# A change to a kernel

A Trainium2 kernel in raw Bass. Each change is traced through the code before it is run; then its result is given, and at the end why.

## The inputs

From the reference program:

~~~python
D_MODEL = 1024
BATCH = 1
SEQ = 256
DEPTH = 2
GRID_W = 64
EPS = 1e-6
Q_BLOCK = 128
ROPE_THETA = 10000.0
NEG_INF = -1e30
N_GROUPS = 4
GROUP_WIDTH = D_MODEL // N_GROUPS
MIX_WIDTH = N_GROUPS * GROUP_WIDTH
D_FF = 256 * ((8 * D_MODEL // 3 + 255) // 256)
NA_HEAD_DIM = 64
NA_HEADS = GROUP_WIDTH // NA_HEAD_DIM
NA_KH = 8
NA_KW = 16
MLA_HEADS = 4
MLA_V = GROUP_WIDTH // MLA_HEADS
MLA_NOPE = 64
MLA_ROPE = 32
MLA_Q_RANK = D_MODEL // 4
MLA_KV_RANK = D_MODEL // 8
DIFF_HEADS = 4
DIFF_V = GROUP_WIDTH // DIFF_HEADS
DIFF_QK = DIFF_V // 2
GQA_HEADS = 4
GQA_KV_HEADS = 2
GQA_DIM = GROUP_WIDTH // GQA_HEADS
T5_BUCKETS = 32
T5_MAX_DIST = 128
A_IN = 3 * NA_HEADS * NA_HEAD_DIM
B_IN = MLA_Q_RANK + MLA_KV_RANK + MLA_ROPE
C_IN = 3 * DIFF_HEADS * DIFF_V
D_IN = (GQA_HEADS + 2 * GQA_KV_HEADS) * GQA_DIM
IN_WIDTH = A_IN + B_IN + C_IN + D_IN
IN_SPLITS = [A_IN, A_IN + B_IN, A_IN + B_IN + C_IN]
DEPTH_2 = 1
HEAD_DIM = 64
RMS_EPS = 1e-6
NEG_INF_2 = -1e30
MOBA_TOPK = 3
def setup_inputs(seed=0):
    out = dict(first_inputs(seed))
    for name, value in second_inputs(seed + 1).items():
        if name != "x":
            out[name + "_2"] = value
    return out
def setup_inputs(seed=0):
    import zlib
    import numpy as np
    out = dict(_drawn_inputs(seed))
    spreads = {}
    factors = {'na_q_norm': 3.113,
     'na_k_norm': 3.04,
     'mla_q_lat_norm': 3.051,
     'mla_q_norm': 3.572,
     'mla_k_norm': 2.885,
     'diff_q_norm': 4.296,
     'diff_k_norm': 3.743,
     'gqa_q_norm': 3.563,
     'gqa_k_norm': 2.885,
     'ffn2_norm': 2.677,
     'pool_scale_2': 2.994,
     'sink_logits_2': 27.181}
    for name, (base, spread) in spreads.items():
        noise = np.random.default_rng([zlib.crc32(name.encode()), seed]).standard_normal(out[name].shape)
        drawn = base * np.exp(spread * noise) if base else spread * noise
        out[name] = __import__('jax').numpy.asarray(drawn.astype(out[name].dtype))
    for name, factor in factors.items():
        out[name] = (out[name] * factor).astype(out[name].dtype)
    return out
~~~

## The kernel

This version passes the check below. Parts that the changes do not touch are left out, as marked.

~~~python
from contextlib import ExitStack
import concourse.bass as bass
from concourse import mybir
F32 = mybir.dt.float32
F32R = mybir.dt.float32r
BF16 = mybir.dt.bfloat16
ALU = mybir.AluOpType
ACT = mybir.ActivationFunctionType
AX_X = mybir.AxisListType.X
P = 128
S = 256
T = S // P
D = 1024
DC = D // P
L = 2
F = 2816
FB = F // 256
GRID = 64
EPS = 1e-6
NEG = -1e30
A0, B0, C0, D0, W1 = 0, 768, 1184, 1952, 2464
IN_BLOCKS = [(0, 256), (256, 256), (512, 256), (768, 256), (1024, 160),
             (1184, 256), (1440, 256), (1696, 256), (1952, 256), (2208, 256)]
AX_, AZ, BQ, BK, BZ, CQ, CK, CV, CZ, GATE = 0, 512, 1024, 1536, 1792, 2304, 2816, 3328, 3840, 4352
PAX, PBQ, PBK, PBV, PCQ, PCK, PCV = 0, 512, 1024, 1152, 0, 1280, 1792
# ... lines 26 to 29 left out
FFN1_AT, MIX_AT, FFN2_AT = 1, 34, 49
R_NA, R_MLA, R_DIFF, R_GQA, R_LAM, R_LI, R_1LI, NROW = 0, 128, 320, 384, 512, 640, 641, 642
K_FFN1, K_MIX, K_FFN2, K_BETA, K_QLAT, K_KVLAT, K_A, K_C, NCOL = 0, 8, 16, 24, 32, 34, 35, 37, 39
I_ID, I_MC, I_MS, I_GC, I_GS, I_NA, I_MB, I_MM, NCONST = 0, 128, 192, 256, 384, 512, 576, 832, 1088
ORDER = [("proj", 0), ("proj", 1), ("norm", "A"), ("proj", 4), ("prep", "A"), ("proj", 3), ("norm", "latent"),
# ... lines 35 to 45 left out
         ("wout", "D")]
UNITS = [("A", 0, 0), ("A", 1, 0), ("C", 0, 0), ("C", 0, 1), ("B", 0, 0), ("B", 1, 0), ("C", 1, 0), ("C", 1, 1),
         ("D", 0, 0), ("D", 1, 0)]
QKT = {"B": 1, "C": 0, "A": 0, "D": 1}
# ... lines 50 to 57 stand in the diff
          ("tproj", 2), ("tproj", 3), ("tproj", 4), ("turn", "b"),
          ("score", 0), ("tproj", 5), ("soft", 0), ("probs", 0), ("pv", 0), ("score", 1),
# ... lines 60 to 66 left out
TPROJ = [(AX_, PAX), (AX_ + 256, PAX + 256), (BQ, PBQ), (BQ + 256, PBQ + 256), (BK, PBK),
         (CQ, PCQ), (CQ + 256, PCQ + 256), (CK, PCK), (CK + 256, PCK + 256), (CV, PCV), (CV + 256, PCV + 256)]
ZPROJ = [AZ, AZ + 256, BZ, BZ + 256, CZ, CZ + 256]
HEAD = [0, 2, 1, 3]
# ... lines 71 to 73 left out
    for step in order:
# ... lines 75 to 84 left out
        return 1 if step[1] in "ABCD" else 2
    return {"latent": 2, "probs": 2, "pool": 2, "mixpool": 2}.get(step[0], 0)
def build(nc, a):
    with ExitStack() as ctx:
        def sb(name, shape, dt=F32):
            return ctx.enter_context(nc.sbuf_tensor(name, shape, dt))
        def sem(name):
            return ctx.enter_context(nc.semaphore(name))
        x = sb("x", [P, T, D])
        hn = sb("hn", [P, T, D])
        hT_hi = sb("hT_hi", [P, DC, S], F32R)
        hT_lo = sb("hT_lo", [P, DC, S], F32R)
        act_hi = sb("act_hi", [P, 2, 2, S], F32R)
        act_lo = sb("act_lo", [P, 2, 2, S], F32R)
# ... lines 99 to 103 left out
        bias_buf = sb("bias_buf", [P, 3072])
# ... lines 105 to 107 left out
        col = sb("col", [P, NCOL])
        const = sb("const", [P, NCONST])
        stat = sb("stat", [P, 96])
        half = sb("half", [P, 32])
# ... lines 112 to 120 left out
        ident = const[:, I_ID:I_ID + P]
# ... lines 122 to 133 left out
        final_row = hn[:, 0, :]
        square_out = probsT
# ... lines 136 to 138 left out
        acc = ctx.enter_context(nc.psum_tensor("acc", [P, 4, 512], F32))
# ... lines 140 to 144 left out
        raw_in = [sem(f"raw_in{i}") for i in range(RING)]
        hi_set = sem("hi_set")
        lo_set = sem("lo_set")
        slot_begun = sem("slot_begun")
        arrive = sem("arrive")
        layer_open = sem("layer_open")
# ... lines 151 to 175 stand in the diff
        max_set = lsem("max_set")
        exp_set = lsem("exp_set")
        prob_set = lsem("prob_set")
        pv_full = lsem("pv_full")
        y_set = lsem("y_set")
        ynorm_set = lsem("ynorm_set")
        lam_exp, lam_in = lsem("lam_exp"), lsem("lam_in")
        sink_exp = lsem("sink_exp")
        k_twice_set = lsem("k_twice_set")
        merged = lsem("merged")
        FFN_PJ = 2 * FB
        pj1, tr1, pj_end, tr_end = number(ORDER, FFN_PJ, 8, pj_fills, tr_fills)
        FFN2_TR, FFN2_PJ = tr_end, pj_end
        LAYER_TR, LAYER_PJ = tr_end + 4, pj_end + FFN_PJ
        pj2, tr2, _, _ = number(ORDER2, 0, 4, pj_fills, tr_fills)
# ... lines 191 to 196 stand in the diff
            for f in range(max(first, first + n - 2), first + n):
                eng.wait_ge(tr_free[f % 2], f // 2 + 1)
# ... lines 199 to 208 left out
        for step in ORDER2:
            TAIL_WIDTH += {"tproj": [SLOT], "zproj": [SLOT], "merge": [SLOT, SLOT // 2]}.get(step[0], [])
        TAIL_WIDTH += [SLOT] * 4
        layer_steps = []
# ... lines 213 to 220 stand in the diff
                sp.dma_start(slot_view, src).then_inc(raw_in[r % RING], 16)
            def cols(w, l, c0, n=256):
                return w[bass.ds(l, 1), :, bass.ds(c0, n)].rearrange("o (c p) n -> p (o c) n", p=P)
# ... lines 224 to 229 left out
            def ffn(l, base, wg, wu, wd):
                load(colslot(base), cols(wg, l, 0), base, l)
                load(colslot(base + 1), cols(wu, l, 0), base + 1, l)
                with sp.Fori(0, FB // 2) as i:
                    for k in range(2):
                        pos = base + 2 + 3 * k
                        load(colslot(pos), cols(wg, l, i * 512 + (k + 1) * 256), pos, l, i)
                        load(colslot(pos + 1), cols(wu, l, i * 512 + (k + 1) * 256), pos + 1, l, i)
                        load(rowslot(pos + 2), rows(wd, l, i * 512 + k * 256), pos + 2, l, i)
                load(rowslot(base + 32), rows(wd, l, (FB - 1) * 256), base + 32, l)
# ... lines 240 to 274 left out
        def _(pe):
# ... lines 276 to 295 left out
            def product(out, lhs, rhs, first, last, begins=False, **kw):
                ins = pe.matmul(out, lhs[0], rhs[0], start=first, stop=False, **kw)
                if begins:
                    ins.then_inc(slot_begun, 1)
                pe.matmul(out, lhs[0], rhs[1], start=False, stop=False, **kw)
                return pe.matmul(out, lhs[1], rhs[0], start=False, stop=last, **kw)
# ... lines 302 to 305 left out
            def hT(k, a0=0, a1=S):
                return hT_hi[:, k, a0:a1], hT_lo[:, k, a0:a1]
            def gate_up(r, used, l, i=None):
                for w in range(2):
                    wv = slot(r + w, l, i)
                    for c in range(2):
                        if w == 0 and used is not None:
                            pe.wait_ge(pj_free[c], used)
                        for k in range(DC):
                            ins = product(pj[c][:, w, :], wv(k, c * P, (c + 1) * P), hT(k), k == 0, k == DC - 1,
                                          begins=(c == 0 and k == 0))
                        if w == 1:
                            ins.then_inc(pj_full[c], 1)
# ... lines 319 to 332 stand in the diff
                    pe.matmul(acc[:, b, :], zero[:], zero[:].unsqueeze(1).to_broadcast((1, 4, P)),
                              start=True, stop=False, skip_group_check=True)
                wait_tr_done(pe, f0, 4)
                n0 = pj0 // 2
                gate_up(base, n0 if n0 else None, l)
                with pe.Fori(0, FB // 2) as i:
                    for k in range(2):
                        gate_up(base + 2 + 3 * k, i * 2 + (n0 + k + 1), l, i)
                        down(base + 4 + 3 * k, k, i * 2 + (act0 + k + 1), l, i)
                down(base + 32, 0, act0 + FB, l, last=True)
            def token_proj(f, r, l, n):
                bank = begin_pj(f)
                wv = slot(r, l, None, DC, n)
                for t in range(T):
                    for k in range(DC):
                        ins = product(bank[:, t, 0:n], hT(k, t * P, (t + 1) * P), wv(k, 0, n), k == 0, k == DC - 1,
                                      begins=(t + k == 0))
# ... lines 350 to 379 left out
            def pair_blocks(view, c0, n):
                return [[view[:, t, c0 + j * P:c0 + (j + 1) * P] for t in range(T)] for j in range(n)]
# ... lines 382 to 401 stand in the diff
                    kind, k = step
                    if kind == "proj":
                        token_proj(pj1[step], SLOT_OF[step], l, IN_BLOCKS[k][1])
                    elif kind == "latent":
                        pe.wait_ge(prep_set, PREP_SET.index("latent") + 1)
# ... lines 407 to 462 left out
                    elif kind == "pv":
# ... lines 464 to 468 left out
                        def v(h, kt):
                            if m == "B":
                                return v_b[:, kt, h * 64:(h + 1) * 64]
                            c0 = {"A": A0 + 512 + HEAD[h] * 64, "C": C0 + 512 + (hf + 2 * h) * 64,
# ... lines 473 to 475 left out
                    elif kind == "yturn":
                        pe.wait_ge(ynorm_set, YNORM_SET.index(k) + 1)
                        c0 = 256 * "ABCD".index(k)
                        turn_blocks(tr1[step], pair_blocks(hn, c0, 2), P, P)
                    elif kind == "wout":
                        first, last = step == MIX_SLOTS[-4], step == MIX_SLOTS[-1]
                        if first:
                            pe.wait_ge(y_set, len(UNITS))
                        r, f = SLOT_OF[step], tr1[("yturn", k)]
# ... lines 485 to 497 stand in the diff
            def block_T(f, r, rhs, chunks):
                bank = begin_pj(f)
                wv = slot(r, L, None, chunks, 256)
                for j in range(2):
                    for k in range(chunks):
                        ins = product(bank[:, j, :], wv(k, j * P, (j + 1) * P), rhs(k), k == 0, k == chunks - 1,
                                      begins=(j + k == 0))
                ins.then_inc(pj_full[f % 2], 1)
            for step in ORDER2:
# ... lines 507 to 513 left out
                elif kind == "pool":
                    pe.wait_ge(up_in, 32)
# ... lines 516 to 559 left out
                elif kind == "pv":
# ... lines 561 to 566 left out
                    def v(h, kt):
                        c0 = PBV + hf * 64 if m == "b" else PCV + (4 * hf + HEAD[h]) * 64
# ... lines 569 to 578 left out
            for b in range(4):
                wv = slot(r + b, L, None, 2, 1024)
                pe.wait_ge(m_set, b + 1)
# ... lines 582 to 593 stand in the diff
            def round_slot(r, l, i=None, width=None):
                w = width or slot_width(r)
                act.wait_ge(raw_in[r % RING], loads(r, l, i))
                act.wait_ge(slot_begun, number_of(r, l, i))
                act.activation(w_hi[r % RING][:, 0:w], raw[r % RING][:, 0:w], ACT.Copy).then_inc(hi_set, 1)
            def gain_out(f0, gain, pieces=range(4)):
                for m in pieces:
# ... lines 601 to 605 left out
                    ins.then_inc(hx_set, 1)
            def silu(full, before=None):
                if before is not None:
                    act.wait_ge(act_set, before)
                for c in range(2):
                    act.wait_ge(pj_full[c], full)
                act.activation(silu_buf, pj_all[:, :, 0, :], ACT.Silu).then_inc(silu_set, 1)
            def ffn(l, base, pj0, act0, f0, gain):
                gain_out(f0, gain)
                n0 = pj0 // 2
                look_ahead(base, l)
                look_ahead(base + 1, l)
                silu(n0 + 1, act0 if act0 else None)
                with act.Fori(0, FB // 2) as i:
                    for k in range(2):
                        look_ahead(base + 2 + 3 * k, l, i)
                        look_ahead(base + 3 + 3 * k, l, i)
                        silu(i * 2 + (n0 + k + 2), i * 2 + (act0 + k + 1))
                        look_ahead(base + 4 + 3 * k, l, i)
                look_ahead(base + 32, l)
# ... lines 626 to 632 left out
            def squares(name):
# ... lines 634 to 651 left out
                else:
                    if name == "B":
                        wait_evac([pj1[("latent_up", 0)] + j for j in range(4)])
                        act.wait_ge(krope_set, 1)
                        src = qk_b
                    elif name == "yC":
                        act.wait_ge(y_set, max(u for u, m in enumerate(UNITS) if m[0] == "C") + 1)
# ... lines 659 to 665 left out
                    act.wait_ge(ms_set, last)
                    ins = act.activation(scratch[:, 0:n].rearrange("p (t n) -> p t n", t=T), src, ACT.Square)
                ins.then_inc(sq_set, 1)
            def exps(u, nk, src, scale):
                act.wait_ge(max_set, u + 1)
                for h in range(4):
                    ins = act.activation(probs[u % 2][:, h, 0:nk * P], src[:, h, 0:nk * P], ACT.Exp,
                                         bias=smx[:, u % 2, h:h + 1], scale=scale,
                                         accum_out=ssum[:, u % 2, h:h + 1])
                ins.then_inc(exp_set, 1)
            def probs_out(u, f0, nh, nk):
                for m in range(2):
                    wait_tr_full(act, f0 + m)
# ... lines 679 to 684 stand in the diff
                        rpb = a["na_rpb"]
                        src = bass.AP(tensor=rpb.tensor, offset=((l * 4 + HEAD[h]) * 15 + 5 - r) * 31 + 15,
# ... lines 687 to 709 stand in the diff
                for step in ORDER:
                    kind, k = step
                    if kind == "proj":
                        c0, w = IN_BLOCKS[k]
# ... lines 714 to 716 left out
                        act.activation(proj[:, :, c0:c0 + w], pj[f % 2][:, :, 0:w], ACT.Copy).then_inc(pj_free[f % 2], 1)
                    elif kind == "latent":
                        f0 = tr1[step]
                        for m in range(2):
# ... lines 721 to 726 left out
                            ins.then_inc(hx_set, 1)
# ... lines 728 to 751 left out
                    elif kind == "score":
                        m = UNITS[k][0]
                        scale = {"A": None, "B": 96 ** -0.5, "C": None, "D": 0.125}[m]
                        if scale is None:
                            exps(k, T, probs[k % 2], 1.0)
                        else:
# ... lines 758 to 782 stand in the diff
                nonlocal r
                if r + 2 <= len(TAIL_WIDTH):
                    round_slot(r + 2, L, None, TAIL_WIDTH[r + 1])
                r += 1
            for step in ORDER2:
# ... lines 788 to 790 left out
                if kind == "tproj":
                    f, c0 = pj2[step], TPROJ[k][1]
                    wait_pj_full(act, f)
                    act.activation(proj[:, :, c0:c0 + 256], pj[f % 2], ACT.Copy).then_inc(pj_free[f % 2], 1)
# ... lines 795 to 810 left out
                elif kind == "merge":
                    f = pj2[step]
                    if k % 4 == 0:
# ... lines 814 to 816 left out
                        act.activation(br_hi, zT[:, k // 4], ACT.Copy).then_inc(hx_set, 1)
# ... lines 818 to 820 left out
                    act.activation(gate_buf, pj[f % 2], ACT.Exp, scale=-1.0).then_inc(pj_free[f % 2], 1)
                    tail_ahead()
            for b in range(4):
                act.wait_ge(merged, 9 + b)
                act.activation(hT_hi[:, 2 * b:2 * b + 2, :], mT[:, 2 * b:2 * b + 2, :], ACT.Copy).then_inc(hx_set, 1)
            for b in range(4):
                tail_ahead()
# ... lines 828 to 836 stand in the diff
            hx = [0]
            def step_(ins, s=vec):
                count[s] = count.get(s, 0) + 1
                ins.then_inc(s, 1)
                dve.wait_ge(s, count[s])
# ... lines 842 to 852 stand in the diff
                w = width or slot_width(r)
                dve.wait_ge(hi_set, number_of(r, l, i))
                dve.tensor_tensor(w_lo[r % RING][:, 0:w], raw[r % RING][:, 0:w], w_hi[r % RING][:, 0:w].bitcast(F32),
                                  ALU.subtract).then_inc(lo_set, 1)
            def gain_out(f0, gain, pieces=range(4)):
                for m in pieces:
                    hx[0] += 1
                    dve.wait_ge(hx_set, hx[0])
# ... lines 861 to 865 left out
                    ins.then_inc(tr_free[(f0 + m) % 2], 1)
            def gate(silus, frees, buf):
                dve.wait_ge(silu_set, silus)
                dve.tensor_tensor(silu_buf, silu_buf, pj_all[:, :, 1, :], ALU.mult).then_inc(pj_free[0], 1)
                dve.wait_ge(pj_free[0], frees)
# ... lines 871 to 877 stand in the diff
                look_ahead(base + 1, l)
                gate(act0 + 1, n0 + 1, 0)
                with dve.Fori(0, FB // 2) as i:
                    for k in range(2):
                        look_ahead(base + 2 + 3 * k, l, i)
                        look_ahead(base + 3 + 3 * k, l, i)
# ... lines 884 to 894 stand in the diff
                               "yC": (hn[:, :, 512:768], 4), "yD": (hn[:, :, 768:1024], 1)}[name]
                width = src.shape[-1] // groups
                at, n = STAT[name]
                st = stat[:, at:at + n].rearrange("p (t g) -> p t g", t=T)
                return src.rearrange("p t (g d) -> p t g d", g=groups), st, groups, width
            def mean_squares(name):
                dve.wait_ge(sq_set, SQUARED.index(name) + 1)
# ... lines 902 to 911 left out
            def normalize(name, signal):
                dve.wait_ge(rstd_set, ROOTS.index(name) + 1)
# ... lines 914 to 942 left out
            def maxima(u, nk, src, sink=None):
                if sink is None:
                    step_(dve.tensor_reduce(smx[:, u % 2, :], src, AX_X, ALU.max, negate=True))
                else:
                    step_(dve.tensor_reduce(smx[:, u % 2, :], src, AX_X, ALU.max))
                    step_(dve.tensor_tensor(smx[:, u % 2, :], smx[:, u % 2, :], sink, ALU.max))
                    step_(dve.tensor_scalar(smx[:, u % 2, :], smx[:, u % 2, :], -1.0, None, ALU.mult))
            def heads_out(y, u):
                step_(dve.tensor_tensor(y.rearrange("p (i b d) -> p b i d", i=2, b=2),
# ... lines 952 to 975 stand in the diff
                step_(dve.tensor_reduce(lam[:, 0:2], sl, AX_X, ALU.add), lam_in)
# ... lines 977 to 979 left out
                for step in ORDER:
# ... lines 981 to 985 left out
                    elif kind == "prep":
                        if k == "latent":
                            dve.wait_ge(rstd_set, ROOTS.index(k) + 1)
# ... lines 989 to 1057 left out
                    elif kind == "pv":
# ... lines 1059 to 1067 left out
                        elif m == "B":
                            step_(dve.tensor_tensor(y.rearrange("p (h d) -> p h d", h=4), o.rearrange("p (h d) -> p h d", h=4),
# ... lines 1070 to 1097 stand in the diff
                if r + 2 <= len(TAIL_WIDTH):
                    rest_of_slot(r + 2, L, None, TAIL_WIDTH[r + 1])
                r += 1
            for step in ORDER2:
# ... lines 1102 to 1104 left out
                if kind == "mixpool":
                    for m in range(2):
# ... lines 1107 to 1115 left out
                        ins.then_inc(tr_free[f % 2], 1)
# ... lines 1117 to 1163 left out
                elif kind == "merge":
                    f = pj2[step]
                    tail_ahead()
                    if k % 4 == 0:
                        hx[0] += 1
                        dve.wait_ge(hx_set, hx[0])
# ... lines 1170 to 1177 left out
                    dve.tensor_tensor(gate_buf, gate_buf, pj[(f + 1) % 2], ALU.mult).then_inc(pj_free[(f + 1) % 2], 1)
# ... lines 1179 to 1183 left out
            for b in range(4):
                hx[0] += 1
                dve.wait_ge(hx_set, hx[0])
                two = slice(2 * b, 2 * b + 2)
                dve.tensor_tensor(hT_lo[:, two, :], mT[:, two, :], hT_hi[:, two, :].bitcast(F32), ALU.subtract
# ... lines 1189 to 1208 stand in the diff
        @block.gpsimd
        def _(pool):
            pool.dma_start(t5[:, 0:4], a["t5_bias"]).then_inc(t5_in, 16)
# ... lines 1212 to 1230 stand in the diff
                        pool.wait_ge(pj_free[f % 2], f // 2 + 1)
                        pool.tensor_copy(qk_b[:, :, 384:768].rearrange("p t (h d) -> p t h d", h=4)[:, :, :, 64:96],
# ... lines 1233 to 1251 stand in the diff
    pos = np.arange(S)
    const = np.zeros((P, NCONST), f)
    const[:, I_ID:I_ID + P] = np.eye(P, dtype=f)
# ... lines 1255 to 1257 left out
    seq, row, col = angles(pos), angles(pos // GRID), angles(pos % GRID)
    def cosines(*angs):
        return np.concatenate([np.concatenate([np.cos(g), np.cos(g)], 1) for g in angs], 1)
# ... lines 1261 to 1285 left out
_DIRECT = ["x", "ffn1_w_gate", "ffn1_w_up", "ffn1_w_down", "w_in", "na_rpb", "w_out",
           "ffn2_w_gate", "ffn2_w_up", "ffn2_w_down", "final_norm", "t5_bias", "w_in_2", "pool_w_2", "sink_logits_2",
           "w_proj_a_2", "w_proj_b_2", "w_proj_c_2", "w_out_2", "final_norm_g_2"]
def kernel(**inputs):
# ... lines 1290 to 1295 left out
    arrays = {n: np.ascontiguousarray(g[n]) for n in _DIRECT}
    arrays.update(constants())
    def rows(l):
        first = 0.8 - 0.6 * np.exp(-0.3 * l)
        fixed = np.array([first, 1.0 - first], np.float32)
        return np.concatenate([g["na_q_norm"][l], g["na_k_norm"][l], g["mla_q_norm"][l], g["mla_k_norm"][l],
                               g["diff_q_norm"][l], g["diff_k_norm"][l], g["gqa_q_norm"][l], g["gqa_k_norm"][l],
                               g["diff_lambda"][l].reshape(-1), fixed])
# ... lines 1304 to 1316 stand in the diff
    aps["rpb_skewed"] = nc.dram_tensor("rpb_skewed", (L, P, 1536), F32, kind="Internal").ap()
    aps["t5_line"] = nc.dram_tensor("t5_line", (4, 512), F32, kind="Internal").ap()
    aps["t5_skewed"] = nc.dram_tensor("t5_skewed", (P, 4, 384), F32, kind="Internal").ap()
    aps["out"] = nc.dram_tensor("out", (1, S, D), F32, kind="ExternalOutput").ap()
# ... lines 1321 to 1323 left out
~~~

## The check

Each version is built for the chip and then run in the instruction-level simulator with its race detector on. The run must end, and the outputs must be finite and agree with the reference within bounds. A version can fail by a data race, a semaphore race, a deadlock, NaN or inf, wrong values, a read of memory that it has not written, or a refusal by the build. The simulator fills memory that was never written with NaN and refuses most reads of bytes that still belong to an earlier tile.

## Change 1, to the kernel above

~~~diff
--- before.py
+++ after.py
@@ -50,8 +50,8 @@
 MIX_SLOTS = [step for step in ORDER if step[0] in ("proj", "latent_up", "wout")]
 SLOT_OF = {step: MIX_AT + n for n, step in enumerate(MIX_SLOTS)}
 UP_AT = SLOT_OF[("latent_up", 0)]
-ROOTS = ["ffn1", "mix"] + [step[1] for step in ORDER if step[0] == "norm"] + ["ffn2", "final"]
-STAT = {"ffn1": (0, 2), "mix": (0, 2), "ffn2": (0, 2), "final": (0, 2), "A": (2, 16), "B": (18, 16), "C": (34, 32),
+ROOTS = [step[1] for step in ORDER if step[0] == "norm"]
+STAT = {"A": (2, 16), "B": (18, 16), "C": (34, 32),
         "D": (66, 12), "latent": (78, 4), "yA": (82, 2), "yB": (84, 2), "yC": (86, 8), "yD": (94, 2)}
 ORDER2 = [("tproj", 0), ("tproj", 1), ("pool", 0), ("zproj", 0), ("zproj", 1), ("mixpool", 0),
           ("zproj", 2), ("zproj", 3), ("zproj", 4), ("zproj", 5),
@@ -151,25 +151,28 @@
         x_in, const_in, t5_in, t5_line, t5_out, t5_skew, rpb_skew, out_done = map(
             sem, ("x_in", "const_in", "t5_in", "t5_line", "t5_out", "t5_skew", "rpb_skew", "out_done"))
         ones_set, t5_full, out_set = map(sem, ("ones_set", "t5_full", "out_set"))
+        x_set = sem("x_set")
+        sumsq = sem("sumsq")
+        x_ms = sem("x_ms")
+        x_rstd = sem("x_rstd")
+        hn_act, hn_vec = sem("hn_act"), sem("hn_vec")
+        acc_full = sem("acc_full")
+        row_in, col_in, final_in = map(sem, ("row_in", "col_in", "final_in"))
+        tables_in = sem("tables_in")
         lsem = sem
         pj_full, pj_free = [[lsem(f"pj_{w}{i}") for i in range(2)] for w in ("full", "free")]
         tr_full, tr_free = [[lsem(f"tr_{w}{i}") for i in range(2)] for w in ("full", "free")]
-        row_in, col_in, up_in, nab_in, final_in, t5_bias_in = map(
-            lsem, ("row_in", "col_in", "up_in", "nab_in", "final_in", "t5_bias_in"))
+        up_in, nab_in, t5_bias_in = map(lsem, ("up_in", "nab_in", "t5_bias_in"))
         nab_set = lsem("nab_set")
         krope_set = lsem("krope_set")
         vec = lsem("vec")
-        x_set = lsem("x_set")
-        sumsq = lsem("sumsq")
         ms_set = lsem("ms_set")
         rstd_set = lsem("rstd_set")
-        hn_act, hn_vec = lsem("hn_act"), lsem("hn_vec")
         silu_set = lsem("silu_set")
         act_set = lsem("act_set")
         hx_set = lsem("hx_set")
         br_set = lsem("br_set")
         m_set = lsem("m_set")
-        acc_full = lsem("acc_full")
         sq_set = lsem("sq_set")
         prep_set = lsem("prep_set")
         score_full = lsem("score_full")
@@ -191,6 +194,12 @@
         PREP_SET = [s[1] for s in ORDER if s[0] == "prep" and s[1][0] != "y"]
         YNORM_SET = [s[1][1] for s in ORDER if s[0] == "prep" and s[1][0] == "y"]
         SQUARED = [s[1] for s in ORDER if s[0] == "norm"]
+        def norm_no(l, j, t):
+            return l * 8 + (2 * j + t + 1)
+        def hn_no(l, j):
+            return l * 3 + (j + 1 if j < 3 else j)
+        def acc_no(l, n, t):
+            return l * 6 + (2 * n + t + 1)
         def wait_tr_full(eng, f):
             eng.wait_ge(tr_full[f % 2], f // 2 + 1)
         def wait_tr_done(eng, first, n):
@@ -213,8 +222,9 @@
         block = ctx.enter_context(nc.Block())
         @block.sync
         def _(sp):
-            sp.dma_start(x[:], a["x"][0].rearrange("(t p) d -> p t d", p=P)).then_inc(x_in, 16)
-            sp.dma_start(const[:], a["const"]).then_inc(const_in, 16)
+            for t in range(T):
+                sp.dma_start(x[:, t, :], a["x"][0, t * P:(t + 1) * P, :]).then_inc(x_in, 16)
+            sp.dma_start(ident, a["const"][:, I_ID:I_ID + P]).then_inc(const_in, 16)
             sp.sem_inc(lo_set, RING)
             def load(slot_view, src, r, l, i=None):
                 sp.wait_ge(lo_set, number_of(r, l, i))
@@ -319,14 +329,13 @@
             def down(r, buf, ready, l, i=None, last=False):
                 wv = slot(r, l, i, 2, 1024)
                 pe.wait_ge(act_set, ready)
-                for c in range(2):
-                    for t in range(T):
-                        for h in range(2):
-                            x_ = [v[:, buf, c, t * P:(t + 1) * P] for v in (act_hi, act_lo)]
-                            ins = product(acc[:, 2 * t + h, :], x_, wv(c, h * 512, (h + 1) * 512), False,
-                                          last and c == 1, begins=(c + t + h == 0), skip_group_check=True)
-                if last:
-                    ins.then_inc(acc_full, 1)
+                for t, c in [(t, c) for t in range(T) for c in range(2)]:
+                    for h in range(2):
+                        x_ = [v[:, buf, c, t * P:(t + 1) * P] for v in (act_hi, act_lo)]
+                        ins = product(acc[:, 2 * t + h, :], x_, wv(c, h * 512, (h + 1) * 512), False,
+                                      last and c == 1, begins=(c + t + h == 0), skip_group_check=True)
+                    if last and c == 1:
+                        ins.then_inc(acc_full, 1)
             def ffn(l, base, pj0, act0, f0):
                 turn_hn(f0)
                 for b in range(4):
@@ -382,20 +391,20 @@
             def doubled():
                 return [[k_twice[:, t, n * P:(n + 1) * P] for t in range(T)] for n in range(2)]
             def out_rows(wv, c0, first, last):
-                for c in range(2):
-                    for t in range(T):
-                        for h in range(2):
-                            ins = product(acc[:, 2 * t + h, :], hT(c0 + c, t * P, (t + 1) * P),
-                                          wv(c, h * 512, (h + 1) * 512), first and c == 0, last and c == 1,
-                                          begins=(c + t + h == 0))
-                if last:
-                    ins.then_inc(acc_full, 1)
+                for t, c in [(t, c) for t in range(T) for c in range(2)]:
+                    for h in range(2):
+                        ins = product(acc[:, 2 * t + h, :], hT(c0 + c, t * P, (t + 1) * P),
+                                      wv(c, h * 512, (h + 1) * 512), first and c == 0, last and c == 1,
+                                      begins=(c + t + h == 0))
+                    if last and c == 1:
+                        ins.then_inc(acc_full, 1)
+            def hn_ready(l, j):
+                pe.wait_ge(hn_act, hn_no(l, j))
+                pe.wait_ge(hn_vec, hn_no(l, j))
             with pe.Fori(0, L) as l:
-                pe.wait_ge(hn_act, 1)
-                pe.wait_ge(hn_vec, 1)
+                hn_ready(l, 0)
                 ffn(l, FFN1_AT, 0, 0, 0)
-                pe.wait_ge(hn_act, 2)
-                pe.wait_ge(hn_vec, 2)
+                hn_ready(l, 1)
                 turn_hn(4)
                 wait_tr_done(pe, 4, 4)
                 for step in ORDER:
@@ -485,13 +494,11 @@
                         wv = slot(r, l, None, 2, 1024)
                         pe.wait_ge(tr_free[f % 2], f // 2 + 1)
                         out_rows(wv, 2 * "ABCD".index(k), first, last)
-                pe.wait_ge(hn_act, 3)
-                pe.wait_ge(hn_vec, 3)
+                hn_ready(l, 2)
                 ffn(l, FFN2_AT, FFN2_PJ, FB, FFN2_TR)
                 pe.sem_inc(arrive, 1)
                 pe.wait_ge(layer_open, l + 1)
-            pe.wait_ge(hn_act, 1)
-            pe.wait_ge(hn_vec, 1)
+            hn_ready(L, 0)
             turn_hn(0)
             wait_tr_done(pe, 0, 4)
             r = 1
@@ -582,12 +589,14 @@
                 out_rows(wv, 2 * b, b == 0, b == 3)
         @block.scalar
         def _(act):
-            def norm_in(k, first=False):
-                act.wait_ge(x_set, k + 1)
+            def sum_squares(l, j):
                 for t in range(T):
-                    act.activation(square_out[t][:].rearrange("p a b c -> p (a b c)"), x[:, t, :], ACT.Square, accum_out=stat[:, t:t + 1]).then_inc(sumsq, 1)
-            def norm_scale(k, kr):
-                act.wait_ge(rstd_set, kr + 1)
+                    act.wait_ge(x_set, norm_no(l, j, t))
+                    act.activation(square_out[t][:].rearrange("p a b c -> p (a b c)"), x[:, t, :], ACT.Square,
+                                   accum_out=stat[:, t:t + 1]).then_inc(sumsq, 1)
+            def norm_x(l, j):
+                sum_squares(l, j)
+                act.wait_ge(x_rstd, norm_no(l, j, 0))
                 act.activation(hn[:, 0, :], x[:, 0, :], ACT.Copy, scale=stat[:, 0:1]).then_inc(hn_act, 1)
             def look_ahead(r, l, i=None):
                 round_slot(r + 2, l, i)
@@ -679,6 +688,11 @@
                     act.activation(probsT[u % 2][:, nh // 2 * m:nh // 2 * (m + 1), 0:nk, :],
                                    tr[(f0 + m) % 2][:, 0:nh // 2 * nk, :].rearrange("p (h k) q -> p h k q", k=nk),
                                    ACT.Copy).then_inc(tr_free[(f0 + m) % 2], 1)
+            act.dma_start(col[:], a["cols"][0]).then_inc(col_in, 16)
+            norm_x(0, 0)
+            round_slot(1, 0)
+            round_slot(2, 0)
+            act.dma_start(const[:, P:NCONST], a["const"][:, P:NCONST]).then_inc(tables_in, 16)
             for l in range(L):
                 for r in range(2):
                     for h in range(4):
@@ -687,23 +701,16 @@
                                       ap=[[31, 6], [-1, GRID], [1, GRID]])
                         dst = a["rpb_skewed"][l, r * GRID:(r + 1) * GRID, h * 384:(h + 1) * 384]
                         act.dma_start(dst.rearrange("p (j k) -> j p k", j=6), src).then_inc(rpb_skew, 16)
-            round_slot(1, 0)
-            round_slot(2, 0)
             with act.Fori(0, L) as l:
-                act.wait_ge(x_set, 1)
-                act.dma_start(col[:], a["cols"][bass.ds(l, 1)].rearrange("o p n -> p (o n)")).then_inc(col_in, 16)
                 act.dma_start(row[:], a["rows"][bass.ds(l, 1), :].to_broadcast((P, NROW))).then_inc(row_in, 16)
-                norm_in(0)
-                norm_scale(0, 0)
+                act.wait_ge(col_in, l * 16 + 16)
+                ffn(l, FFN1_AT, 0, 0, 0, K_FFN1)
                 act.wait_ge(rpb_skew, 16 * 8 * L)
                 act.dma_start(bias_buf[:, 1536:3072],
                               a["rpb_skewed"][bass.ds(l, 1)].rearrange("o p n -> p (o n)")).then_inc(nab_in, 16)
                 act.wait_ge(t5_skew, 16)
                 act.dma_start(t5_bias, a["t5_skewed"]).then_inc(t5_bias_in, 16)
-                act.wait_ge(col_in, 16)
-                ffn(l, FFN1_AT, 0, 0, 0, K_FFN1)
-                norm_in(1)
-                norm_scale(1, 1)
+                norm_x(l, 1)
                 gain_out(4, K_MIX)
                 act.wait_ge(lam_in, 1)
                 act.activation(lam[:, 0:2], lam[:, 0:2], ACT.Exp).then_inc(lam_exp, 1)
@@ -758,25 +765,20 @@
                             exps(k, T, score_ps(k), scale)
                     elif kind == "probs":
                         probs_out(k, tr1[step], 2 if UNITS[k][0] == "C" else 4, T)
-                norm_in(2)
-                norm_scale(2, ROOTS.index("ffn2"))
+                norm_x(l, 2)
                 ffn(l, FFN2_AT, FFN2_PJ, FB, FFN2_TR, K_FFN2)
+                act.sem_inc(arrive, 1)
                 for f in (FFN2_TR + 2, FFN2_TR + 3):
-                    wait_tr_full(act, f)
+                    act.wait_ge(tr_free[f % 2], f // 2 + 1)
                 act.dma_start(final_row, a["final_norm"][bass.ds(l, 1), :].to_broadcast((P, D))).then_inc(final_in, 16)
-                act.wait_ge(x_set, 4)
-                for t in range(T):
-                    act.activation(square_out[t][:].rearrange("p a b c -> p (a b c)"), x[:, t, :], ACT.Square, accum_out=stat[:, t:t + 1]).then_inc(sumsq, 1)
-                act.sem_inc(arrive, 1)
+                act.dma_start(col[:], a["cols"][bass.ds(l + 1, 1)].rearrange("o p n -> p (o n)")).then_inc(col_in, 16)
+                sum_squares(l, 3)
+                norm_x(l, 4)
                 act.wait_ge(layer_open, l + 1)
-            act.wait_ge(x_set, 1)
-            act.dma_start(col[:, 0:12], a["cols2"]).then_inc(col_in, 16)
             act.dma_start(row[:, 0:8], a["sink_logits_2"].to_broadcast((P, 8))).then_inc(row_in, 16)
             act.dma_start(bands, a["bands"]).then_inc(up_in, 16)
             act.dma_start(pool_w, a["pool_w_2"][0].rearrange("g c d -> c g d")).then_inc(up_in, 16)
-            norm_in(0)
-            norm_scale(0, 0)
-            act.wait_ge(col_in, 16)
+            act.wait_ge(col_in, L * 16 + 16)
             gain_out(0, 0)
             r = 1
             def tail_ahead():
@@ -828,9 +830,7 @@
             for f in (tr2[("yturn", "c")], tr2[("yturn", "c")] + 1):
                 wait_tr_full(act, f)
             act.dma_start(final_row, a["final_norm_g_2"].unsqueeze(0).to_broadcast((P, D))).then_inc(final_in, 16)
-            act.wait_ge(x_set, 2)
-            for t in range(T):
-                act.activation(square_out[t][:].rearrange("p a b c -> p (a b c)"), x[:, t, :], ACT.Square, accum_out=stat[:, t:t + 1]).then_inc(sumsq, 1)
+            sum_squares(L, 1)
         @block.vector
         def _(dve):
             count = {}
@@ -842,11 +842,20 @@
             def mean_root(name, inv, post=None):
                 at, n = STAT[name]
                 step_(dve.tensor_scalar(stat[:, at:at + n], stat[:, at:at + n], inv, EPS, ALU.mult, ALU.add), ms_set)
-            def norm_in(k, kr):
-                dve.wait_ge(sumsq, 2 * (k + 1))
-                mean_root("mix", 1.0 / D)
-                dve.wait_ge(rstd_set, kr + 1)
-                step_(dve.tensor_scalar(hn[:, 1, :], x[:, 1, :], stat[:, 1:2], None, ALU.mult), hn_vec)
+            def mean_x(l, j):
+                for t in range(T):
+                    dve.wait_ge(sumsq, norm_no(l, j, t))
+                    dve.tensor_scalar(stat[:, t:t + 1], stat[:, t:t + 1], 1.0 / D, EPS, ALU.mult, ALU.add).then_inc(x_ms, 1)
+            def scale_x(l, j):
+                dve.wait_ge(x_rstd, norm_no(l, j, 1))
+                dve.tensor_scalar(hn[:, 1, :], x[:, 1, :], stat[:, 1:2], None, ALU.mult).then_inc(hn_vec, 1)
+            def norm_last(l, j, signal):
+                mean_x(l, j)
+                dve.wait_ge(final_in, l * 16 + 16)
+                for t in range(T):
+                    dve.wait_ge(x_rstd, norm_no(l, j, t))
+                    dve.scalar_tensor_tensor(x[:, t, :], x[:, t, :], stat[:, t:t + 1], final_row, ALU.mult, ALU.mult
+                                             ).then_inc(signal, 1)
             def look_ahead(r, l, i=None):
                 rest_of_slot(r + 2, l, i)
             def rest_of_slot(r, l, i=None, width=None):
@@ -871,7 +880,7 @@
                 dve.tensor_copy(act_hi[:, buf], silu_buf).then_inc(pj_free[1], 1)
                 dve.wait_ge(pj_free[1], frees)
                 dve.tensor_tensor(act_lo[:, buf], silu_buf, act_hi[:, buf].bitcast(F32), ALU.subtract).then_inc(act_set, 1)
-            def ffn(l, base, pj0, act0, f0, gain, k_acc):
+            def ffn(l, base, pj0, act0, f0, gain):
                 gain_out(f0, gain)
                 n0 = pj0 // 2
                 look_ahead(base, l)
@@ -884,11 +893,11 @@
                         gate(i * 2 + (act0 + k + 2), i * 2 + (n0 + k + 2), (k + 1) % 2)
                         look_ahead(base + 4 + 3 * k, l, i)
                 look_ahead(base + 32, l)
-                dve.wait_ge(acc_full, k_acc)
-                add_acc(0.5)
-            def add_acc(scale):
+            def add_acc(l, n, scale):
                 a4 = acc[:].rearrange("p (t h) n -> p t (h n)", t=T)
-                step_(dve.scalar_tensor_tensor(x[:], a4, scale, x[:], ALU.mult, ALU.add), x_set)
+                for t in range(T):
+                    dve.wait_ge(acc_full, acc_no(l, n, t))
+                    dve.scalar_tensor_tensor(x[:, t, :], a4[:, t, :], scale, x[:, t, :], ALU.mult, ALU.add).then_inc(x_set, 1)
             def groups_of(name):
                 src, groups = {"A": (proj[:, :, A0:A0 + 512], 8), "B": (qk_b, 8), "C": (proj[:, :, C0:C0 + 512], 16),
                                "D": (proj[:, :, D0:D0 + 384], 6), "yA": (hn[:, :, 0:256], 1), "yB": (hn[:, :, 256:512], 1),
@@ -952,24 +961,26 @@
                                         score_ps(u)[:, 0, :].rearrange("p (b i d) -> p b i d", b=2, i=2),
                                         ssum[:, u % 2, :].rearrange("p (b i) -> p b i", b=2).unsqueeze(3).to_broadcast((P, 2, 2, 64)),
                                         ALU.mult), y_set)
-            rest_of_slot(1, 0)
-            rest_of_slot(2, 0)
+            for t in range(T):
+                dve.wait_ge(x_in, 16 * (t + 1))
+                dve.sem_inc(x_set, 1)
+            mean_x(0, 0)
             dve.wait_ge(t5_full, 1)
             dve.tensor_copy(scratch[0:4, 0:511], acc[0:4, 0, 0:511]).then_inc(t5_line, 1)
             dve.memset(scratch[0:4, 511:512], 0.0).then_inc(t5_line, 1)
-            dve.wait_ge(x_in, 16)
-            dve.wait_ge(t5_out, 16)
+            scale_x(0, 0)
+            rest_of_slot(1, 0)
+            rest_of_slot(2, 0)
             with dve.Fori(0, L) as l:
                 count.clear()
                 hx[0] = 0
-                dve.sem_inc(x_set, 1)
-                count[x_set] = 1
-                norm_in(0, 0)
-                dve.wait_ge(col_in, 16)
-                ffn(l, FFN1_AT, 0, 0, 0, K_FFN1, 1)
-                norm_in(1, 1)
+                dve.wait_ge(col_in, l * 16 + 16)
+                ffn(l, FFN1_AT, 0, 0, 0, K_FFN1)
+                add_acc(l, 0, 0.5)
+                mean_x(l, 1)
+                scale_x(l, 1)
                 gain_out(4, K_MIX)
-                dve.wait_ge(row_in, 16)
+                dve.wait_ge(row_in, l * 16 + 16)
                 lp = row[:, R_LAM:R_LAM + 128].rearrange("p (a b d) -> p a b d", a=2, b=2)
                 sl = turned[:, 0:64].rearrange("p (a d) -> p a d", a=2)
                 step_(dve.tensor_tensor(sl, lp[:, :, 0, :], lp[:, :, 1, :], ALU.mult))
@@ -1070,28 +1081,22 @@
                                                     ssum[:, k % 2, :].unsqueeze(2).to_broadcast((P, 4, 64)), ALU.mult), y_set)
                         else:
                             heads_out(y, k)
-                dve.wait_ge(acc_full, 2)
-                add_acc(1.0)
-                norm_in(2, ROOTS.index("ffn2"))
-                ffn(l, FFN2_AT, FFN2_PJ, FB, FFN2_TR, K_FFN2, 3)
-                dve.wait_ge(sumsq, 8)
-                mean_root("final", 1.0 / D)
-                dve.wait_ge(rstd_set, len(ROOTS))
-                dve.wait_ge(final_in, 16)
-                for t in range(T):
-                    step_(dve.scalar_tensor_tensor(x[:, t, :], x[:, t, :], stat[:, t:t + 1], final_row, ALU.mult, ALU.mult),
-                          vec)
+                add_acc(l, 1, 1.0)
+                mean_x(l, 2)
+                scale_x(l, 2)
+                ffn(l, FFN2_AT, FFN2_PJ, FB, FFN2_TR, K_FFN2)
                 layer_steps.append(count[vec])
                 dve.sem_inc(arrive, 1)
+                add_acc(l, 2, 0.5)
+                norm_last(l, 3, x_set)
+                mean_x(l, 4)
+                scale_x(l, 4)
                 dve.wait_ge(layer_open, l + 1)
             count.clear()
-            dve.sem_inc(x_set, 1)
-            count[x_set] = 1
-            norm_in(0, 0)
-            dve.wait_ge(col_in, 16)
+            dve.wait_ge(col_in, L * 16 + 16)
             hx[0] = 0
             gain_out(0, 0)
-            dve.wait_ge(row_in, 16)
+            dve.wait_ge(row_in, L * 16 + 16)
             r = 1
             def tail_ahead():
                 nonlocal r
@@ -1189,20 +1194,13 @@
                                   ).then_inc(m_set, 1)
             for b in range(4):
                 tail_ahead()
-            dve.wait_ge(acc_full, 1)
-            add_acc(1.0)
-            dve.wait_ge(sumsq, 4)
-            mean_root("final", 1.0 / D)
-            dve.wait_ge(rstd_set, 2)
-            dve.wait_ge(final_in, 16)
-            for t in range(T):
-                step_(dve.scalar_tensor_tensor(x[:, t, :], x[:, t, :], stat[:, t:t + 1], final_row, ALU.mult, ALU.mult),
-                      out_set)
-        totals = {nab_set: 1, krope_set: 1, x_set: 4, sumsq: 8, ms_set: len(ROOTS), rstd_set: len(ROOTS),
-                  hn_act: 3, hn_vec: 3, silu_set: 2 * FB, act_set: 2 * FB, hx_set: 18, t5_bias_in: 16, acc_full: 3, prep_set: len(PREP_SET),
+            add_acc(L, 0, 1.0)
+            norm_last(L, 1, out_set)
+        totals = {nab_set: 1, krope_set: 1, ms_set: len(ROOTS), rstd_set: len(ROOTS),
+                  silu_set: 2 * FB, act_set: 2 * FB, hx_set: 18, t5_bias_in: 16, prep_set: len(PREP_SET),
                   score_full: len(UNITS), max_set: len(UNITS), exp_set: len(UNITS), prob_set: 4,
                   pv_full: len(UNITS), y_set: len(UNITS), ynorm_set: 4, sq_set: len(SQUARED), lam_in: 1, lam_exp: 1, vec: layer_steps[0],
-                  row_in: 16, col_in: 16, nab_in: 16, final_in: 16}
+                  nab_in: 16}
         for i in range(2):
             totals[pj_full[i]] = totals[pj_free[i]] = LAYER_PJ // 2
             totals[tr_full[i]] = totals[tr_free[i]] = LAYER_TR // 2
@@ -1212,19 +1210,29 @@
             pool.dma_start(t5[:, 4:515], a["onehot"]).then_inc(t5_in, 16)
             pool.memset(half[:], -0.5).then_inc(ones_set, 1)
             pool.memset(zero[:], 0.0).then_inc(ones_set, 1)
+            pool.wait_ge(ones_set, 2)
+            def roots_x(l, j):
+                for t in range(T):
+                    pool.wait_ge(x_ms, norm_no(l, j, t))
+                    pool.tensor_tensor(stat[:, t:t + 1], stat[:, t:t + 1], half[:, 0:1], ALU.pow).then_inc(x_rstd, 1)
+            roots_x(0, 0)
             pool.wait_ge(t5_line, 2)
             pool.dma_start(a["t5_line"], scratch[0:4, 0:512]).then_inc(t5_out, 16)
             pool.wait_ge(t5_out, 16)
             pool.dma_start(a["t5_skewed"].rearrange("p h j -> h p j"),
                            bass.AP(tensor=a["t5_line"].tensor, offset=127, ap=[[512, 4], [-1, P], [1, 384]])
                            ).then_inc(t5_skew, 16)
-            pool.wait_ge(const_in, 16)
-            pool.wait_ge(ones_set, 2)
+            pool.wait_ge(tables_in, 16)
             def root(k, name):
                 at, n = STAT[name]
                 pool.wait_ge(ms_set, k + 1)
                 pool.tensor_tensor(stat[:, at:at + n], stat[:, at:at + n], half[:, 0:n], ALU.pow).then_inc(rstd_set, 1)
             with pool.Fori(0, L) as l:
+                roots_x(l, 1)
+                pool.wait_ge(nab_in, 16)
+                nb = bias_buf[:, 1536:3072].rearrange("p (g k) -> p g k", k=GRID)
+                mask = const[:, I_NA:I_NA + GRID].unsqueeze(1).to_broadcast((P, 24, GRID))
+                pool.tensor_tensor(nb, nb, mask, ALU.add).then_inc(nab_set, 1)
                 for k, name in enumerate(ROOTS):
                     if name == "B":
                         f = pj1[("proj", 4)]
@@ -1233,19 +1241,16 @@
                                          proj[:, :, B0 + 384:B0 + 416].unsqueeze(2).to_broadcast((P, T, 4, 32))
                                          ).then_inc(krope_set, 1)
                     root(k, name)
-                    if name == "ffn1":
-                        pool.wait_ge(nab_in, 16)
-                        nb = bias_buf[:, 1536:3072].rearrange("p (g k) -> p g k", k=GRID)
-                        mask = const[:, I_NA:I_NA + GRID].unsqueeze(1).to_broadcast((P, 24, GRID))
-                        pool.tensor_tensor(nb, nb, mask, ALU.add).then_inc(nab_set, 1)
+                roots_x(l, 2)
                 pool.wait_ge(arrive, 3)
                 for s, n in totals.items():
                     pool.wait_ge(s, n)
                 for s in (arrive, *totals):
                     pool.sem_clear(s)
                 pool.sem_inc(layer_open, 1)
-            root(0, "mix")
-            root(1, "final")
+                roots_x(l, 3)
+                roots_x(l, 4)
+            roots_x(L, 1)
 def constants():
     import numpy as np
     f = np.float32
@@ -1304,13 +1309,13 @@
     def columns(*vectors):
         return np.concatenate([v.reshape(-1, P).T for v in vectors], 1)
     arrays["rows"] = np.stack([rows(l) for l in range(L)])
-    arrays["cols"] = np.stack([columns(g["ffn1_norm"][l], g["mix_norm"][l], g["ffn2_norm"][l], g["na_beta"][l],
+    cols = [columns(g["ffn1_norm"][l], g["mix_norm"][l], g["ffn2_norm"][l], g["na_beta"][l],
                                        g["mla_beta"][l], np.tile(g["diff_subln"][l], 4), g["gqa_beta"][l],
                                        g["mla_q_lat_norm"][l], g["mla_kv_lat_norm"][l],
                                        np.tile(g["na_q_norm"][l], 2), np.tile(g["na_k_norm"][l], 2),
-                                       np.tile(g["diff_q_norm"][l], 4), np.tile(g["diff_k_norm"][l], 4)) for l in range(L)])
+                                       np.tile(g["diff_q_norm"][l], 4), np.tile(g["diff_k_norm"][l], 4)) for l in range(L)]
+    arrays["cols"] = np.stack(cols + [np.pad(columns(g["norm_g_2"][0], g["pool_scale_2"][0]), ((0, 0), (0, NCOL - 12)))])
     arrays["mla_up"] = np.concatenate([g["mla_w_uq"][:, 0:P], g["mla_w_uq"][:, P:2 * P], g["mla_w_ukv"]], 2)
-    arrays["cols2"] = columns(g["norm_g_2"][0], g["pool_scale_2"][0])
     arrays = {n: np.ascontiguousarray(v) for n, v in arrays.items()}
     aps = {n: nc.dram_tensor("in_" + n, v.shape, mybir.dt.from_np(v.dtype), kind="ExternalInput").ap()
            for n, v in arrays.items()}
~~~

### Trace

1. The diff, hunk by hunk.
- ROOTS and STAT lose "ffn1", "mix", "ffn2", "final".
- `x_set`, `sumsq`, `hn_act`, `hn_vec`, `acc_full`, `row_in`, `col_in`, `final_in` become running semaphores; `x_ms`, `x_rstd`, `tables_in` are new.
- `norm_no`, `hn_no`, `acc_no` give the running counts.
- SP: `x` is loaded by two DMAs, one per t, both on `x_in`; only `ident` is loaded on `const_in`.
- PE `down`, `out_rows`: t outermost, `acc_full` raised once per t; `hn_ready` replaces fixed waits.
- ACT: `sum_squares`, `norm_x`; `col` and the rest of `const` are loaded on ACT; the bias DMAs move after FFN1; `arrive` is raised earlier; the `final_row` DMA waits on `tr_free`; the next `col` is loaded at the end of a layer.
- DVE: `mean_x`, `scale_x`, `norm_last`, per-t `add_acc`; the prologue waits on `x_in` per t and drops `dve.wait_ge(t5_out, 16)`.
- `totals` loses the running semaphores.
- Pool: `roots_x`; waits on `tables_in` instead of `const_in`; the mask add moves to the head of the layer.
- Host: `cols` gets a third, padded entry; `cols2` goes.

2. `x_in`. The writer is
`for t in range(T): sp.dma_start(x[:, t, :], ...).then_inc(x_in, 16)`.
No wait stands between the two DMAs, so both are in flight together. Each moves [128, 1024] fp32, 512 KiB, over 128 partitions.
The waiter is
`dve.wait_ge(x_in, 16 * (t + 1))` followed by `dve.sem_inc(x_set, 1)`.
For t = 0 the wait is for 16, for t = 1 for 32.

3. Does `x_in >= 16` mean that `x[:, 0, :]` has landed? The Trainium skill, page "DMA: Bandwidth & Descriptors", states that each participating engine posts its own +1, that completion is not first-in first-out per issuing engine, and that with two DMAs in flight on one semaphore the early completions of the second can fill the count of the first. A 128-partition transfer uses 16 engines. So 16 can be made of 16 increments from t = 0, of 10 from t = 0 and 6 from t = 1, or, counting whole DMAs, of the t = 1 transfer alone. The wait for 32 needs both and is sound.
The consumer of the first wait is `act.wait_ge(x_set, norm_no(0, 0, 0))`, value 1, then `act.activation(..., x[:, t, :], ACT.Square, accum_out=stat[:, t:t + 1])` with t = 0. No other wait on ACT covers that DMA; ACT has only issued the `col` DMA before it. The old code had one DMA and one wait for 16. The wait for 16 is now one that different increments can meet, and the read of `x[:, 0, :]` behind it is unordered as a consequence.

4. The norm counters. `norm_no(l, j, t) = 8l + 2j + t + 1`.
`x_set`: prologue 1, 2. Layer 0: `add_acc(0,0)` 3, 4 (j = 1), `add_acc(0,1)` 5, 6 (j = 2), `add_acc(0,2)` 7, 8 (j = 3), `norm_last(0,3,x_set)` 9, 10 (j = 4). Layer 1 gives 11 to 18. The tail `add_acc(L,0)` gives 19, 20, and `sum_squares(L, 1)` waits for 16+2+1 = 19 and 20.
`sumsq`, `x_ms`, `x_rstd` each rise by two per norm in the same sequence: ACT runs j = 0 once, then 1, 2, 3, 4 per layer, then (L, 1); `mean_x` and `roots_x` follow the same list. After the prologue each counter has one incrementing engine. The numbers agree.

5. `stat[:, t]` reuse. The Square for j = 4, t = 0 overwrites `stat[:, 0]` after `x_set >= 9`, raised by the `norm_last` instruction that read it. For j = 3 the last readers were `norm_x(l, 2)` on ACT and `scale_x(l, 2)`; PE waited for both in `hn_ready(l, 2)` before the FFN whose `acc_full` leads to `x_set` 7. That chain orders them.

6. `hn_no`: layer 0 waits 1, 2, 3; layer 1 waits 4, 5, 6; the tail waits 7. Increments: prologue 1, then j = 1, 2, 4 per layer give 2, 3, 4 and 5, 6, 7. `acc_no`: six per layer, and the tail waits 13, 14, raised by the last `out_rows`. Both match.

7. PSUM `acc`. `add_acc` for t = 0 reads banks 0 and 1 while PE writes banks 2 and 3 for t = 1, so the banks are disjoint. In `out_rows`, `first and c == 0` still starts each bank `2t+h` before its c = 1 products. Can layer 1's zeroing matmuls overtake `add_acc(0, 2)` for t = 1? They follow `hn_ready(1, 0)`, which needs `hn_vec` 4 from `scale_x(0, 4)`, itself behind `x_rstd` 10, which descends from `x_set` 8. The chain holds.

8. `final_row = hn[:, 0, :]`. `norm_x(l, 4)` writes `hn[:, 0, :]` on ACT while `norm_last` reads `final_row` for both t. ACT's `sum_squares(l, 4)` first waits for `x_set` 9 and 10, and 10 comes from the t = 1 reader, so the write is ordered. `final_in` counts 16, 32, 48 against waits of `l * 16 + 16`, one DMA at a time.

9. The layer barrier. ACT raises `arrive` and then waits on `tr_free` for `FFN2_TR + 2` and `+ 3`; Pool clears `tr_free` after `arrive >= 3`. Can the clear come before ACT's waits? PE and DVE arrive only after their own FFN2 loops, and ACT arrives after its loop, at nearly the same time. No printed line orders ACT's two waits before `pool.sem_clear`. If the clear lands first, ACT waits on a zero that nobody raises before `layer_open`, and `sum_squares(l, 3)` never runs. This is a second semaphore race, with a possible hang, at the end of layer 0.

10. Remaining places. `col_in` has one DMA in flight per wait (16, 32, 48). The next `col` load follows DVE's `tr_free` from `gain_out`, subject to step 9. `tables_in` is awaited by Pool only; DVE's reads of `const` come after `x_rstd` for j = 1, which Pool raises after that wait. The dropped `t5_out` wait is covered the same way, since `roots_x(0, 1)` follows `pool.wait_ge(t5_out, 16)`. The `row` DMA now stands right after `layer_open`, by which point Pool has awaited the totals. PE's wait on `const_in` lies in lines that are left out. The operands are legal: Pool touches SBUF only, and `add_acc` has one PSUM input.

11. Weighing. The counts agree and no build refusal appears. The wait `x_in >= 16` of step 3 stands in the prologue and is ambiguous on every schedule, because the two DMAs are never ordered against each other. The unordered read of `x[:, 0, :]` follows from it and could be reported as a data race instead. The `tr_free` wait against the clear in step 9 comes a whole layer later and is of the same class. The forecast is a failure by a semaphore race at DVE's first wait on `x_in`.

Verdict before the run: it fails with a semaphore race (chance of passing: 5 in 100).

### Result

The version failed with a semaphore race.

~~~text
SemaphoreRace: DVE (I-5504) waits for semaphore $108 x_in >= 16, which can be met by SP (I-52) (incremented it to 16) and also by SP (I-53) (incremented it to 32): on hardware the wait may pass after either.
~~~

## Trying a fix

Step 3 found it: I-52 and I-53 are SP's two `x` loads, raising `x_in` to 16 and 32; DVE's I-5504 is the wait for 16. Each half needs its own semaphore. Step 9's `tr_free` waits are mended too: ACT must arrive after them.

~~~diff
--- before.py
+++ after.py
@@ -152,4 +152,5 @@
             sem, ("x_in", "const_in", "t5_in", "t5_line", "t5_out", "t5_skew", "rpb_skew", "out_done"))
         ones_set, t5_full, out_set = map(sem, ("ones_set", "t5_full", "out_set"))
+        x_half = [x_in, sem("x_in1")]
         x_set = sem("x_set")
         sumsq = sem("sumsq")
@@ -224,5 +225,5 @@
         def _(sp):
             for t in range(T):
-                sp.dma_start(x[:, t, :], a["x"][0, t * P:(t + 1) * P, :]).then_inc(x_in, 16)
+                sp.dma_start(x[:, t, :], a["x"][0, t * P:(t + 1) * P, :]).then_inc(x_half[t], 16)
             sp.dma_start(ident, a["const"][:, I_ID:I_ID + P]).then_inc(const_in, 16)
             sp.sem_inc(lo_set, RING)
@@ -768,7 +769,7 @@
                 norm_x(l, 2)
                 ffn(l, FFN2_AT, FFN2_PJ, FB, FFN2_TR, K_FFN2)
-                act.sem_inc(arrive, 1)
                 for f in (FFN2_TR + 2, FFN2_TR + 3):
                     act.wait_ge(tr_free[f % 2], f // 2 + 1)
+                act.sem_inc(arrive, 1)
                 act.dma_start(final_row, a["final_norm"][bass.ds(l, 1), :].to_broadcast((P, D))).then_inc(final_in, 16)
                 act.dma_start(col[:], a["cols"][bass.ds(l + 1, 1)].rearrange("o p n -> p (o n)")).then_inc(col_in, 16)
@@ -963,5 +964,5 @@
                                         ALU.mult), y_set)
             for t in range(T):
-                dve.wait_ge(x_in, 16 * (t + 1))
+                dve.wait_ge(x_half[t], 16)
                 dve.sem_inc(x_set, 1)
             mean_x(0, 0)
~~~

Each `x` semaphore now receives one DMA, so 16 can only mean that its half has landed. Pool's clear of `tr_free` follows ACT's waits through `arrive`, and DVE raises those counts before it arrives, so no new cycle appears. One semaphore is added. The main risk is a buffer overlap in left-out lines, exposed by the earlier norm or the dropped `t5_out` wait. A pass is more likely than not. Chance of passing: 70 in 100.

The patched version passed the check.

The check passed (the patched version was not run on a chip). The race on `x_in` is cured with the split load kept. The sentence "Each half needs its own semaphore" is too strict: one wait for 32 before either half is used would also be sound, as step 3 says of that wait, but it would give up starting on the first half alone. Moving `act.sem_inc(arrive, 1)` keeps ACT's two `tr_free` waits ahead of Pool's clear and gives up ACT's arrival before them; no run tested that hunk alone, so it is not proven. The forecast's possible buffer overlap was a guess at left-out lines.

## Why change 1 failed

The Trainium skill, page "DMA: Bandwidth & Descriptors", gives the rule: completion is not first-in first-out per issuing engine, and two DMAs in flight on one semaphore can fill each other's count. By that page a chip would be exposed to stale reads of `x` too. Before the change one `sp.dma_start(x[:], ...)` raised `x_in`, so its full count covered both halves.

The trace in hindsight. Step 3 decided it, and the result settles that the wait is reported rather than the read behind it. Step 4 says "each counter has one incrementing engine", which holds: DVE for `x_set` and `x_ms`, ACT for `sumsq`, Pool for `x_rstd`. The second fault, in step 9, is absent from the patched version, which moves `act.sem_inc(arrive, 1)` after the two `tr_free` waits; its failure alone is not run. Step 10 left PE's wait on `const_in` to left-out lines, and its claims about DVE's reads of `const` and about the dropped `t5_out` wait rest on left-out lines as well: `roots_x(0, 1)` comes only after the first FFN, so it covers no earlier reuse of `scratch`.

To carry over. When several DMAs, such as the pieces of a split load, increment the same semaphore, and a later one is ordered neither after the wait nor after the increments that the wait counts, check every wait below the full total: such a wait does not say which DMA has landed.
